# A change to a kernel

A Trainium2 kernel in raw Bass. Each change is traced through the code before it is run; then its result is given, and at the end why.

## The inputs

From the reference program:

~~~python
D_MODEL = 1024
BATCH = 1
SEQ = 1024
DEPTH = 2
PLE_DIM = 256
MIX_WIDTH = D_MODEL
N_EVEN = (DEPTH + 1) // 2
N_ODD = DEPTH // 2
DEEPNORM_ALPHA = (2.0 * DEPTH) ** 0.25
DEEPNORM_BETA = (8.0 * DEPTH) ** -0.25
LN_EPS = 1e-5
RMS_EPS = 1e-6
DN_HEADS = 4
DN_DK = 128
DN_DV = 128
DN_WIDTH = DN_HEADS * DN_DV
DN_QKV = 2 * DN_HEADS * DN_DK + DN_WIDTH
DN_AB = 4 * DN_HEADS
DN_CONV = 5
DN_CHUNK = 64
RK_HEADS = 8
RK_HEAD = 64
RK_WIDTH = RK_HEADS * RK_HEAD
RK_DECAY_LORA = 64
RK_ICLR_LORA = 64
RK_SHIFT = 3 * RK_WIDTH + 2 * RK_DECAY_LORA + RK_ICLR_LORA
RK_GN_EPS = 64e-5
EVEN_SPLITS = [DN_QKV, DN_QKV + DN_AB, DN_QKV + DN_AB + DN_WIDTH, DN_QKV + DN_AB + DN_WIDTH + RK_SHIFT]
EVEN_IN = DN_QKV + DN_AB + DN_WIDTH + RK_SHIFT + RK_WIDTH
RK_SPLITS = [RK_WIDTH, 2 * RK_WIDTH, 3 * RK_WIDTH, 3 * RK_WIDTH + RK_DECAY_LORA, 3 * RK_WIDTH + 2 * RK_DECAY_LORA]
HY_WIDTH = MIX_WIDTH
HY_ORDER = 2
HY_SHORT = 3
HY_EMB = 33
HY_FILTER_WIDTH = 64
HY_TARGET = 1e-2
def setup_inputs(seed=0):
    out = dict(first_inputs(seed))
    for name, value in second_inputs(seed + 1).items():
        if name != "x":
            out[name + "_2"] = value
    return out
def setup_inputs(seed=0):
    import zlib
    import numpy as np
    out = dict(_drawn_inputs(seed))
    spreads = {}
    factors = {'dn_norm': 8.0,
     'rk_w2': 8.0,
     'rk_a0': 8.0,
     'rk_a2': 2.967,
     'rk_k_k': 8.0,
     'rk_k_a': 8.0,
     'rk_r_k': 4.063,
     'rk_ln_w': 8.0,
     'rk_ln_b': 8.0,
     'hy_conv_b': 8.0,
     'hy_ffn_w1': 5.451,
     'hy_ffn_b1': 8.0,
     'hy_ffn_w2': 5.875,
     'hy_ffn_b2': 8.0,
     'hy_ffn_w3': 5.767,
     'hy_ffn_b3': 8.0,
     'hy_ffn_freq': 8.0,
     'hy_ffn_out': 5.511,
     'hy_deltas': 8.0,
     'ple_norm': 4.399,
     'ada_b_2': 3.422,
     'norm1_gain_2': 8.0,
     'mla_q_a_gain_2': 8.0,
     'mla_w_q_b_2': 3.943,
     'mla_kv_a_gain_2': 8.0,
     'mla_q_gain_2': 8.0,
     'mla_k_gain_2': 8.0,
     'nsa_q_gain_2': 8.0,
     'nsa_kc_gain_2': 8.0,
     'nsa_ks_gain_2': 8.0,
     'nsa_kw_gain_2': 8.0,
     'cmp_pos_k_2': 8.0,
     'cmp_w1_k_2': 5.369,
     'cmp_w2_k_2': 5.106,
     'cmp_pos_v_2': 8.0,
     'norm2_gain_2': 8.0}
    for name, (base, spread) in spreads.items():
        noise = np.random.default_rng([zlib.crc32(name.encode()), seed]).standard_normal(out[name].shape)
        drawn = base * np.exp(spread * noise) if base else spread * noise
        out[name] = jnp.asarray(drawn.astype(out[name].dtype))
    for name, factor in factors.items():
        out[name] = (out[name] * factor).astype(out[name].dtype)
    return out
~~~

## The kernel

This version passes the check below. Parts that the changes do not touch are left out, as marked.

~~~python
from contextlib import ExitStack
import numpy as np
import concourse.bass as bass
from concourse import mybir
F32 = mybir.dt.float32
I32 = mybir.dt.int32
F32R = mybir.dt.float32r
BF16 = mybir.dt.bfloat16
ALU = mybir.AluOpType
ACT = mybir.ActivationFunctionType
AX = mybir.AxisListType
ds = bass.ds
T = 1024
D = 1024
P = 128
# ... lines 16 to 27 left out
class Stage:
    def __init__(self, nc, tag):
        self.nc, self.tag, self.sems, self.ctx = nc, tag, [], ExitStack()
    def sb(self, name, shape, dt=F32):
        return self.ctx.enter_context(self.nc.sbuf_tensor(f"{self.tag}_{name}", shape, dt))
    def sb2(self, name, shape):
        with self.nc.sbuf_tensor(f"{self.tag}_{name}_plain", shape, F32) as plain:
# ... lines 35 to 39 left out
        self.sems.append(self.nc.alloc_semaphore(name=f"{self.tag}_{name}"))
# ... lines 41 to 50 left out
class Kept:
    def __init__(self, nc, name, tiles, split=False):
        self.ctx = ExitStack()
        make = lambda part: self.ctx.enter_context(nc.sbuf_tensor(f"kept_{name}{part}", [P, tiles, T], F32))
        self.is_split, self.tiles = split, tiles
        if split:
            self.hi = make("_hi")
            with nc.sbuf_tensor(f"kept_{name}_lo_plain", [P, tiles, T], F32) as plain:
                self.lo_plain = plain
            self.lo = make("_lo")
        else:
            self.t = make("")
    def tile(self, n):
        return self.t[:, ds(n, 1), :].rearrange("p a t -> p (a t)")
    def tile_at(self, n):
# ... lines 66 to 71 stand in the diff
        self.ring = self.ctx.enter_context(nc.sbuf_tensor(f"{tag}_ring", [P, 2, 8, P], F32))
        self.w_in = [nc.alloc_semaphore(name=f"{tag}_first_w{u}") for u in range(2)]
        self.stored = nc.alloc_semaphore(name=f"{tag}_given_stored")
        self.wt = wt
    def free(self):
        self.ctx.close()
class SecondNorm:
    def __init__(self, nc, gains, first_w):
        self.ctx = ExitStack()
        sb = lambda name, *shape: self.ctx.enter_context(nc.sbuf_tensor(f"second_{name}", list(shape), F32))
        self.h, self.ident, self.gain = sb("h", P, 8, T), sb("ident", P, P), sb("gain", P, 2, 8)
        self.inv, self.raw = sb("inv", P, 8), sb("raw", P, 8, P)
        self.gain_in, self.w_in, self.stored = (nc.alloc_semaphore(name=f"second_{n}") for n in ("gain_in", "w_in", "stored"))
        self.gains, self.first_w = gains, first_w
        self.hn = Kept(nc, "hn", 8, split=True)
    def free(self):
        self.hn.free()
        self.ctx.close()
class Chain:
    def __init__(self, eng, sem, base=0):
        self.eng, self.sem, self.base, self.n = eng, sem, base, 0
# ... lines 93 to 106 left out
    def __init__(self, st, kt, wt, split):
        self.kt, self.wt, self.split = kt, wt, split
        self.raw = st.sb("w", [P, 2, kt, P])
        if split:
            self.hi, self.lo = st.sb("w_hi", [P, 2, kt, P]), st.sb("w_lo", [P, 2, kt, P])
            self.upper_done, self.lower_done = st.sem2("w_upper"), st.sem2("w_lower")
        self.w_in = st.sem2("w_in")
    def load(self, sp, i, u, prod, per):
        if self.split:
            sp.wait_ge(self.lower_done[u], i)
        else:
            sp.wait_ge(prod[u], per * i)
        sp.dma_start(self.raw[:, u, :, :], self.wt(2 * i + u)).then_inc(self.w_in[u], 16)
# ... lines 120 to 122 left out
        raw, hi, lo = (t[:, u, :, :].rearrange("p k m -> p (k m)") for t in (self.raw, self.hi, self.lo))
# ... lines 124 to 137 left out
def tiled(ap):
    return ap.rearrange("(k p) t -> p k t", p=P)
# ... lines 140 to 152 left out
    KT = 8
    def __init__(self, st, a, dst, lo, hi, per_turn, room=None):
        self.NB = per_turn
        self.a, self.dst, self.lo, self.count = a, dst, lo, hi - lo
        self.part = 0 if lo == 0 else 1
        self.c, self.silu_c, self.b, self.g, self.one = (st.sb("mod_" + n, [P, m]) for n, m in (
            ("c", 8), ("silu", 8), ("bias", 48), ("gains", 16), ("one", 1)))
        self.w, self.acc = room or (st.sb("mod_w", [P, self.NB, 8, P]), st.sb("mod_acc", [P, hi - lo, P]))
        self.mod = st.sb("mod", [P, 64])
        self.ps = st.ps("mod_ps", [P, H2])
        self.const_in, self.one_set, self.silu_done, self.w_in, self.added, self.prod, self.vec, self.stored = (
            st.sem("mod_" + n) for n in ("const_in", "one_set", "silu_done", "w_in", "added", "prod", "vec", "stored"))
# ... lines 165 to 191 left out
        acc = self.acc[:, ds(i * self.NB, self.NB), :]
# ... lines 193 to 213 left out
class RopeTables(Beside):
    start = 0
    def __init__(self, st, a, c, dst, room=None):
        self.a, self.consts, self.dst = a, c, dst
        self.pi = st.sb("rope_int", [P, T], I32)
        self.pf, self.n, self.z = room or [st.sb("rope_" + x, [P, T]) for x in ("pos", "n", "z")]
        self.cols = st.sb("rope_cols", [P, 4, 3])
        self.const_in, self.vec, self.done, self.stored, self.float_pos = (
            st.sem("rope_" + x) for x in ("const_in", "vec", "done", "stored", "float_pos"))
    def sync_first(self, sp):
        sp.dma_start(self.pi[:, :], self.a["positions"].partition_broadcast(P)).then_inc(self.const_in, 16)
        sp.dma_start(self.cols[:, :, :], self.consts["inv_freq"]).then_inc(self.const_in, 16)
    def vector_first(self, dve):
        dve.wait_ge(self.const_in, 32)
        dve.tensor_copy(self.pf[:, :], self.pi[:, :]).then_inc(self.float_pos, 1)
        dve.wait_ge(self.float_pos, 1)
    def vector_turn(self, dve, i):
        i -= self.start
        if not 0 <= i < 4:
            return
        ch = Chain(dve, self.vec, 9 * i)
        col = lambda j: self.cols[:, ds(i, 1), j:j + 1].rearrange("p a b -> p (a b)")
        z, n = self.z[:, :], self.n[:, :]
        dve.wait_ge(self.stored, 16 * i)
        ch(dve.tensor_scalar(z, self.pf[:, :], col(0), None, ALU.mult))
        ch(dve.tensor_scalar(n, z, 1 / TWO_PI, None, ALU.mult))
        ch(dve.tensor_scalar(n, n, col(1), None, ALU.add))
        ch(dve.tensor_scalar(n, n, MAGIC, MAGIC, ALU.add, ALU.subtract))
        for part in (PI_1, PI_2, PI_3):
            ch(dve.scalar_tensor_tensor(z, n, -part, z, ALU.mult, ALU.add))
        ch(dve.tensor_scalar(z, z, col(2), None, ALU.add))
        ch(dve.tensor_scalar(z, z, PI_BELOW, -PI_BELOW, ALU.min, ALU.max))
    def scalar_turn(self, act, i):
        i -= self.start
        if not 0 <= i < 4:
            return
        act.wait_ge(self.vec, 9 * i + 9)
        act.activation(self.z[:, :], self.z[:, :], ACT.Sin).then_inc(self.done, 1)
        act.wait_ge(self.done, i + 1)
        act.dma_start(self.dst[ds(i, 1)].rearrange("a p t -> (a p) t"), self.z[:, :]).then_inc(self.stored, 16)
    def sync_last(self, sp):
        sp.wait_ge(self.stored, 64)
class Several(Beside):
    def __init__(self, *works):
        self.works = works
# ... lines 259 to 288 left out
def linear(nc, tag, srcs, kt, wt, nt, dst, kind="copy", side=(), side_row=(0, 0), col=None, width=T,
           alpha=1.0, beside=None, split=True, unroll=False):
# ... lines 291 to 471 left out
def norm(nc, tag, src, kt, dst, scale, bias, eps, average, centre=False, gains=None):
# ... lines 473 to 477 left out
        sq = st.sb("sq", [P, 2, T])
# ... lines 479 to 492 left out
        consts = 1 + (len(gains) if gains is not None else 0)
# ... lines 494 to 564 left out
def linear_conv(nc, tag, x, wt, nt, taps, w, dst, bias=False, silu=False, l2=None, shift=False,
# ... lines 566 to 568 left out
    turns = nt // 2
    with Stage(nc, tag) as st:
        weights = Weights(st, 8, wt, True)
        if fill is not None:
            raw = st.sb("raw", [P, 8, T])
# ... lines 574 to 576 left out
        acc = st.sb("acc", [P, 2, T])
# ... lines 578 to 581 left out
            sq, r, rinv, os = (st.sb(n, [P, 2, T]) for n in ("sq", "r", "rinv", "o"))
# ... lines 583 to 589 left out
        ready, per = (out_ready, 1) if l2 else ((silu_done, 1) if silu else (tap, taps))
        consts = 1 + (2 if l2 else 0)
# ... lines 592 to 601 left out
        with nc.Block(no_gpsimd_drain=True) as block:
# ... lines 603 to 739 left out
            def _(pool):
                with pool.Fori(0, turns) as i:
                    extra.gpsimd_turn(pool, i)
                    for u in range(2):
                        pool.wait_ge(ready[u], per * i + per)
                        pool.dma_start(rows(dst, (2 * i + u) * P), last[:, u, :]).then_inc(stored[u], 16)
                for u in range(2):
                    pool.wait_ge(stored[u], 16 * turns)
def bc4(t):
# ... lines 749 to 755 stand in the diff
    NH = 4
    with Stage(nc, tag) as st:
        ident, tri, cap = st.sb("ident", [P, P]), st.sb("tri", [P, 2, P]), st.sb("cap", [P, 2, P])
        ident64, masks = st.sb("ident64", [P, RH]), st.sb("masks", [P, 2, LV, RH])
# ... lines 760 to 768 left out
        first = [st.ps(f"first{d}", [P, NH, P]) for d in range(2)]
        second = [st.ps(f"second{d}", [P, NH, P]) for d in range(2)]
# ... lines 771 to 776 left out
        per = [{n: st.sem(f"{n}{d}") for n in names} for d in range(2)]
        bufs = [{n: st.sb(f"{n}{d}", [P, NH, P]) for n in ("eg", "dt", "kb", "rest", "vn", "vt", "s", "sd", "o")} for d in range(2)]
        turns = [[{n: st.sb(f"{n}{d}{u}", [P, NH, P]) for n in ("ktok", "vb", "kbd", "qd", "pt", "xtf")}
                  for u in range(2)] for d in range(2)]
        ends = [[st.sb(f"ends{d}{u}", [P, 2, NH]) for u in range(2)] for d in range(2)]
        at, x, xt, ys = ([st.sb(f"{n}{d}", [P, NH, RH]) for d in range(2)] for n in ("at", "x", "xt", "ys"))
# ... lines 783 to 787 left out
        early, late = [block(0), block(1)], [block(1), block(0)]
# ... lines 789 to 796 left out
        with nc.Block(no_gpsimd_drain=True) as block_:
            @block_.sync
            def _(sp):
# ... lines 800 to 802 left out
                for c in range(NCH):
                    for d in range(2):
                        s = per[d]
                        if c >= 2:
                            for n in ("v_turned", "k_turned", "qk", "kb", "qd"):
# ... lines 808 to 813 stand in the diff
                    pool.memset(bufs[d]["s"][:, :, :], 0.0).then_inc(zeroed, 1)
                    for u in range(2):
                        pool.memset(turns[d][u]["xtf"][:, :, :], 0.0).then_inc(zeroed, 1)
# ... lines 817 to 956 left out
                    dve.tensor_tensor(turns[d][c % 2]["vb"][:, :, :], first[d][:, :, :], bl4(beta_of(d, c)),
                                      ALU.mult).then_inc(s["v_scaled"], 1)
# ... lines 959 to 1223 left out
                def outputs(d, k):
                    s, b, t = per[d], bufs[d], turns[d][k % 2]
                    pe.wait_ge(s["v_copied"], k + 1)
                    pe.wait_ge(s["v_tail"], k + 1)
                    pe.wait_ge(s["pt"], k + 1)
                    pe.wait_ge(s["qd"], k + 1)
                    for h in range(NH):
                        pe.matmul(second[d][:, h, :], b["s"][:, h, :], t["qd"][:, h, :], start=True, stop=False)
                        mm = pe.matmul(second[d][:, h, :], b["vn"][:, h, :], t["pt"][:, h, :], start=False, stop=True)
                    mm.then_inc(s["out"], 1)
# ... lines 1234 to 1306 left out
RH = 64
RPAIRS = 4
RCH = T // RH
def front(nc, tag, x, fill, wt, a, c, qkv, s_rk, gates, decayed, shared, last_decay):
    C = float(np.exp(-0.5))
    HT = H2
    NB, HB = T // P, HT // P
# ... lines 1314 to 1320 left out
    source = [{"q": 0, "v": 8, "s": 12, "g": 26}[k] + i for k, i in order]
    at = {t: n for n, t in enumerate(order)}
# ... lines 1323 to 1335 left out
    with Stage(nc, tag) as st:
        raw_w, w_hi, w_lo = (st.sb(n, [P, 2, 8, P]) for n in ("w", "w_hi", "w_lo"))
        raw = st.sb("raw", [P, 8, T])
        pre, acc = st.sb("pre", [P, 2, T + 4]), st.sb("acc", [P, 3, T])
# ... lines 1340 to 1382 left out
        with nc.Block(no_gpsimd_drain=True) as block:
            @block.sync
            def _(sp):
                def load(n):
                    if n >= 2:
                        sp.wait_ge(w_lower, n - 1)
                    sp.dma_start(raw_w[:, n % 2, :, :], wt(source[n])).then_inc(w_in[n % 2], 16)
# ... lines 1390 to 1635 left out
            def _(dve):
# ... lines 1637 to 1742 left out
                for n in range(NT):
# ... lines 1744 to 1766 left out
                    if i == 2 and g < NU - 1:
                        scale_keys(g + 1)
# ... lines 1769 to 1775 stand in the diff
    GT = GROUP * RH
    with Stage(nc, tag) as st:
        ident, masks = st.sb("ident", [P, RH]), st.sb("masks", [P, 2, LV, RH])
        strict, incl = st.sb("strict", [P, 2, RH]), st.sb("incl", [P, 2, RH])
        banks = [[st.ps(f"bank{n}{d}", [P, 2 * RPAIRS, RH]) for n in "aydg"] for d in range(2)]
# ... lines 1781 to 1784 left out
        per = [{n: st.sem(f"{n}{d}") for n in names} for d in range(2)]
        given = [[early[:, 7 * d:7 * d + 7, :].rearrange("p n (k t) -> p n k t", k=RPAIRS),
                  st.sb(f"in{d}1", [P, 7, RPAIRS, GT])[:, :, :, :]] for d in range(2)]
        bufs = [{n: st.sb(f"{n}{d}", [P, RPAIRS, RH]) for n in ("x", "ys", "rest", "u", "s", "sd")} for d in range(2)]
        turns = [[{n: st.sb(f"{n}{d}{u}", [P, w * RPAIRS, RH]) for n, w in (("vb", 2), ("kt", 1), ("aa", 2), ("xt", 1))}
                  for u in range(2)] for d in range(2)]
        first, second = slice(0, RPAIRS), slice(RPAIRS, 2 * RPAIRS)
        off = [st.sb(f"off{d}", [P, LV, RPAIRS, RH]) for d in range(2)]
        g = [[st.sb(f"g{d}{u}", [P, 2 * RPAIRS, RH]) for u in range(2)] for d in range(2)]
        def piece(d, i, n):
            j = i % GROUP if d == 0 else GROUP - 1 - i % GROUP
            return given[d][i // GROUP % 2][:, n, :, j * RH:(j + 1) * RH]
        def chunk(d, i):
# ... lines 1798 to 1805 stand in the diff
                        mm = pe.matmul(out[own, h, :], a[own, h, :], b[own, h, :], start=(n == 0), stop=(n == len(terms) - 1))
            return mm
        with nc.Block(no_gpsimd_drain=True) as block:
            @block.sync
            def _(sp):
# ... lines 1811 to 1832 stand in the diff
                pool.wait_ge(const_in, 64)
                for i in range(RCH):
                    for d in range(2):
                        pool.wait_ge(per[d]["aa_ready"], i + 1)
                        pool.wait_ge(per[d]["y_done"], i * LV)
# ... lines 1838 to 1842 left out
            def _(pe):
                pe.wait_ge(const_in, 64)
                pe.wait_ge(state_zeroed, 2)
                one = ident[:, :].unsqueeze(1).to_broadcast([P, RPAIRS, RH])
# ... lines 1847 to 1853 stand in the diff
                    by_head(pe, A[:, first, :], (piece(d, i, 6), one))
                    by_head(pe, A[:, second, :], (piece(d, i, 3), one)).then_inc(s["vb_turned"], 1)
                    by_head(pe, DD[:, first, :], (piece(d, i, 4), one)).then_inc(s["k_turned"], 1)
                def gates(d, i):
                    s, G = per[d], banks[d][3]
                    if i >= 2:
                        pe.wait_ge(s["y_copied"], i - 1)
                    by_head(pe, G[:, first, :], (piece(d, i, 1), piece(d, i, 5)))
                    by_head(pe, G[:, second, :], (piece(d, i, 2), piece(d, i, 5))).then_inc(s["gt"], 1)
                def level_y(d, i, l):
                    s, b = per[d], bufs[d]
                    Y = banks[d][1]
# ... lines 1866 to 1870 left out
                    by_head(pe, Y[:, first, :], (off[d][:, l, :, :], b["x"][:, :, :] if l else one)).then_inc(s["y_done"], 1)
                def level_z(d, i, l):
                    s, b, t = per[d], bufs[d], turns[d][i % 2]
                    A, Y, DD, G = banks[d]
                    pe.wait_ge(s["ys_copied"], i * (LV - 1) + l)
# ... lines 1876 to 1878 left out
                    if l < LV - 1:
                        by_head(pe, DD[:, first, :], (t["xt"], b["ys"]))
                    by_head(pe, A[:, first, :], (b["ys"], t["xt"])).then_inc(s["z_done"], 1)
                def read_state(d, k):
# ... lines 1883 to 1888 stand in the diff
                            ).then_inc(s["read"], 1)
                def solve(d, k):
                    s, b, t = per[d], bufs[d], turns[d][k % 2]
                    G = banks[d][3]
# ... lines 1893 to 1905 stand in the diff
                        if inner:
                            begin(d, i)
                    for d in range(2):
                        if inner:
# ... lines 1910 to 1918 left out
                    for d in range(2):
                        if outer:
                            solve(d, i - 1)
                        if inner:
                            level_z(d, i, 1)
                    for d in range(2):
# ... lines 1925 to 1935 stand in the diff
                                level_z(d, i, l)
            @block.scalar
            def _(act):
                for i in range(RCH + 1):
                    inner, outer, k = i < RCH, i > 0, i - 1
                    for d in range(2):
                        if inner:
                            s, t = per[d], turns[d][i % 2]
                            A, Y, DD, G = banks[d]
                            act.wait_ge(s["vb_turned"], i + 1)
                            if i >= 2:
                                act.wait_ge(s["y_out"], i - 1)
                            act.activation(t["vb"][:, :, :], A[:, :, :], ACT.Copy).then_inc(s["vb_copied"], 1)
                            act.wait_ge(s["k_turned"], i + 1)
                            act.activation(t["kt"][:, :, :], DD[:, first, :], ACT.Copy).then_inc(s["k_copied"], 1)
                    for d in range(2):
                        if outer:
# ... lines 1953 to 1955 left out
                            act.activation(bufs[d]["rest"][:, :, :], banks[d][3][:, first, :], ACT.Copy).then_inc(s["rest"], 1)
                    for l in range(1, LV):
                        for d in range(2):
                            s = per[d]
                            if inner:
                                act.wait_ge(s["y_done"], i * LV + l + 1)
                                act.wait_ge(s["z_done"], i * (LV - 1) + l - 1)
                                act.activation(bufs[d]["ys"][:, :, :], banks[d][1][:, first, :], ACT.Copy).then_inc(s["ys_copied"], 1)
                        for d in range(2):
                            s = per[d]
                            if outer and l == 1:
# ... lines 1967 to 1973 stand in the diff
                                               ACT.Copy).then_inc(s["y_copied"], 1)
            @block.vector
            def _(dve):
                for d in range(2):
                    dve.memset(bufs[d]["s"][:, :, :], 0.0).then_inc(state_zeroed, 1)
                dve.wait_ge(state_zeroed, 2)
                dve.wait_ge(const_in, 64)
                for i in range(RCH + 1):
                    inner, outer, k = i < RCH, i > 0, i - 1
# ... lines 1983 to 2019 left out
                    for l in range(1, LV):
                        for d in range(2):
                            s, b, t = per[d], bufs[d], turns[d][i % 2]
                            A, Y, DD, G = banks[d]
                            if inner:
                                dve.wait_ge(s["z_done"], i * (LV - 1) + l)
                                dve.wait_ge(s["x_ready"], i * XN + 2 * l)
                                if l < LV - 1:
                                    dve.tensor_tensor(b["x"][:, :, :], b["x"][:, :, :], DD[:, first, :],
                                                      ALU.add).then_inc(s["x_ready"], 1)
                                dve.tensor_tensor(t["xt"][:, :, :], t["xt"][:, :, :], A[:, first, :],
# ... lines 2031 to 2037 stand in the diff
                                                  ALU.add).then_inc(s["s_ready"], 1)
def mixer_prefetch(o_dn, gates, shared):
    own = [(3 * t + n, rows(x, t * P)) for t in range(4) for n, x in enumerate((o_dn[0], o_dn[1], gates))]
    return own + [(12, rows(gates, 5 * P)), (13, rows(shared[0], P))]
def mixer_outputs(nc, tag, mix, early, yk, early_in, early_count, gates, shared, c, dn_cols, rk_cols):
    order = ("d0", "d1", "r0", "d2", "r1", "d3", "r2", "r3")
    NT, NB = len(order), T // P
    rk = [m[0] == "r" for m in order]
    tile = [int(m[1]) for m in order]
    before = [sum(rk[:j]) for j in range(NT + 1)]
    place = [{0: (14, 15, 16, 17), 1: (12, 13, 18, 19), 2: (0, 1, 2, 3), 3: (4, 5, 6, 7)}[t] if r else (3 * t, 3 * t + 1, 3 * t + 2)
             for r, t in zip(rk, tile)]
    with Stage(nc, tag) as st:
        st.sems.append(early_in)
        own, sq = st.sb("own", [P, 6, T]), st.sb("sq", [P, 2, T])
# ... lines 2053 to 2259 left out
    for part in (PI_1, PI_2, PI_3):
        ch(dve.scalar_tensor_tensor(z, n, -part, z, ALU.mult, ALU.add))
    ch(dve.tensor_scalar(z, z, TWO_PI * shift, None, ALU.add))
    ch(dve.tensor_scalar(z, z, PI_BELOW, -PI_BELOW, ALU.min, ALU.max))
def hyena_project(nc, tag, x, held, after, w, dst, gate, a, c, pm, inv_norm, mod, rope):
# ... lines 2265 to 2279 stand in the diff
        total = [raw[:, 6 + n, :].rearrange("p (f c) -> p f c", f=2) for n in range(2)]
        angle = raw[:, 7, :]
# ... lines 2282 to 2295 left out
            return {NT + 1: 0, NT + 3: 1, NT + 4: 2, NT + 5: 3}.get(n)
        def units_at(n):
# ... lines 2298 to 2304 stand in the diff
                sp.wait_ge(after.w_in[0], 16)
                sp.dma_start(wc[:, :, :], w).then_inc(taps_in, 16)
                sp.dma_start(feats[:, :], c["feats"]).then_inc(net_in, 16)
                for e in range(2):
                    for t, src in ((w1[:, e, :], a["hy_w1"]), (w23[:, :, e, :], a["hy_w23"]), (cw[e * HW:e * HW + HW, :], a["hy_cols"])):
# ... lines 2310 to 2313 left out
                for j in range(NU):
                    q, k, u = j // PER_Q, j % PER_Q, j % 2
                    sp.wait_ge(plus, j + 1)
                    sp.dma_start(pm[q, 0, k * P:(k + 1) * P, :], s_out[:, u, :]).then_inc(s_stored[u], 16)
# ... lines 2318 to 2336 left out
                def load(n):
                    pool.wait_ge(w_lower[n % 2], n // 2)
                    pool.dma_start(raw_w[:, n % 2, :, :], after.wt(n)).then_inc(w_in[n % 2], 16)
# ... lines 2340 to 2553 left out
def turn(nc, tag, src, c, dst, tables=()):
# ... lines 2555 to 2600 left out
    def __init__(self, eng, sem):
        self.eng, self.sem, self.n = eng, sem, 0
# ... lines 2603 to 2612 left out
        i, turns = 2 * q + 2, [(4 + 2 * q, "turn"), (5 + 2 * q, "turn")] if q < 2 else [None, None]
# ... lines 2614 to 2617 left out
    at = {name: n for n, name in enumerate(order)}
# ... lines 2619 to 2625 left out
        first = zz[:, :, :, :, :].rearrange("p r k f c -> p (r k f c)").rearrange("p (n t) -> p n t", t=T)
# ... lines 2627 to 2639 left out
        def room(sem_wait, name):
            n = at[name]
            if n < 2:
                return
            last = order[n - 2]
            if last[1] == "turn":
                sem_wait(turned, 2 * (last[0] + 1))
            else:
                sem_wait(taken, len([x for x in order[:n - 1] if x[1] != "turn"]))
# ... lines 2649 to 2933 left out
    feats = np.concatenate([t[:, None], np.cos(ang), -np.sin(ang)], axis=1).astype(f)[order]
    times = np.ones((T, 2), f)
    times[:, 0] = -t[order]
    times[0, 1] = 0.0
# ... lines 2938 to 2970 left out
    for kind, count in (("qb", 6), ("kn", 4), ("vm", 4)):
# ... lines 2972 to 2993 left out
    at = {kind_i: s for s, kind_i in enumerate(SLOTS)}
# ... lines 2995 to 3016 left out
        hn, raw, x, ring = ahead.hn, ahead.raw, ahead.h[:, 0:6, :], ahead.h[:, 6:8, :]
        w_hi, w_lo = st.sb("w_hi", [P, 2, 8, P]), st.sb("w_lo", [P, 2, 8, P])
        (plain_hi, cq_hi), (plain_lo, cq_lo) = st.sb2("cq_hi", [P, 6, T]), st.sb2("cq_lo", [P, 6, T])
        ck, xs, sq = st.sb("ck", [P, 2, T]), st.sb("xs", [P, T]), st.sb("sq", [P, T])
# ... lines 3021 to 3028 left out
        acc = plain_lo[:, 2:6, :].rearrange("p a (b m) -> p (a b) m", m=P)
# ... lines 3030 to 3057 left out
                def load(s):
                    n, (kind, i) = turn_of[s], SLOTS[s]
                    sp.wait_ge(lower_done, n)
                    if n == 0:
                        return
                    src = a["w_q_b"][i] if kind == "qb" else a["w_in2"][W_TILE[kind][i]]
                    sp.dma_start(raw[:, 0:depth(s), :], src).then_inc(w_in, 16)
# ... lines 3065 to 3505 left out
        first, n = last_step[u] - len(units[u][3]) + 1, len(units[u][3])
# ... lines 3507 to 3510 left out
    early = [(u, p, blocks, i == len(units[u][4]) - 1) for u in range(2) for i, (p, blocks) in enumerate(units[u][4])]
# ... lines 3512 to 3788 left out
        first = 4 * (u % 2)
# ... lines 3790 to 3793 left out
    def __init__(self, nc):
        self.ctx = ExitStack()
        enter = self.ctx.enter_context
        self.room = enter(nc.sbuf_tensor("att_room", [P, 2, 16, 256], F32))
        self.ident, self.masks = enter(nc.sbuf_tensor("att_ident", [P, P], F32)), enter(nc.sbuf_tensor("att_masks", [P, 4, P], F32))
        self.identb = enter(nc.sbuf_tensor("att_identb", [P, P], BF16))
        self.maskb = enter(nc.sbuf_tensor("att_maskb", [P, 4, P], BF16))
        self.early_in = [nc.alloc_semaphore(name=f"att_early_in{h}") for h in range(2)]
        flat = self.room[:, :, :, :].rearrange("p m l c -> p (m l c)")
        self.q = flat[:, 0:4 * T].rearrange("p (h t) -> p h t", t=T)
        self.k = [flat[:, (4 + x) * T:(5 + x) * T] for x in range(2)]
    def load_queries(self, sp, q, k, qn, ksw, g, h, sem):
        cols = slice(h * H2, h * H2 + H2)
        heads = qn.rearrange("(h d) t -> d h t", d=64)
# ... lines 3808 to 3812 left out
    def free(self):
        self.ctx.close()
# ... lines 3815 to 3844 left out
        w1 = [share.room[:, m, :, :] for m in range(2)]
        w2 = [st.sb(f"w2{m}", [P, 2, 64]) for m in range(2)]
        pos = [st.sb(f"pos{m}", [P, 16]) for m in range(2)]
        pc, hid = st.sb("pc", [P, 4]), st.sb("hid", [P, 4, N2])
        av, ro, g, cs = st.sb("avg", [64, 64]), st.sb("rot", [64, 64]), st.sb("gain", [64, 1]), st.sb("cs", [64, 2, T])
        kc, sq, rt, ri, xn, xc, kn = (st.sb(n, [64, N2]) for n in ("kc", "sq", "r", "ri", "xn", "xc", "kn"))
# ... lines 3851 to 3862 left out
        po, side = st.ps("po", [P, 2, H2]), st.ps("side", [P, H2])
# ... lines 3864 to 4278 left out
    for part in range(2):
        SLOTS += [("gu", 22 * part + n) for n in range(22)] + [("dn", 8 * part + n) for n in range(8)]
    NS = len(SLOTS)
    at = {x: s for s, x in enumerate(SLOTS)}
# ... lines 4283 to 4286 left out
        raw = st.sb("w", [P, 16, P])
# ... lines 4288 to 4290 left out
        side, ya, yb = (st.sb(n, [P, 2, T]) for n in ("side", "ya", "yb"))
# ... lines 4292 to 4314 left out
                def load(s):
                    kind, n = SLOTS[s]
                    alone = deep(s) == 11 or (s >= 1 and deep(s - 1) == 11)
                    sp.wait_ge(lower_done, s if alone else max(s - 1, 0))
                    sp.wait_ge(tapped, gus(s) if alone else gus(max(s - 1, 0)))
                    src = {"mg": lambda: a["w_o2"][n], "wo": lambda: a["w_out2"][n], "gu": lambda: a["w_gu"][n],
                           "dn": lambda: a["w_down"][n % 8][:, 11 * (n // 8):11 * (n // 8) + 11, :]}[kind]()
                    sp.dma_start(raw_of(s), src).then_inc(w_in[s % 2], 16)
# ... lines 4323 to 4602 left out
    first = np.where(np.arange(P)[None] > q, 0, NEG)
# ... lines 4604 to 4618 left out
    parts = np.split(w, np.cumsum([768, 256, 32, 512, 128, 128, 128, 128, 128, 128, 24, 1024]), axis=1)
# ... lines 4620 to 4657 left out
    x2, low = dram("x2", D, T), dram("low", D, T)
# ... lines 4659 to 4693 left out
    qkv, ab, gate, rk, rgate = np.split(w, [1536, 1552, 2064, 3792], axis=1)
# ... lines 4695 to 4702 left out
    dn = g("dn_norm").reshape(P, 1, 1)
# ... lines 4704 to 4716 left out
def kernel(**inputs):
# ... lines 4718 to 4720 left out
    given = {**first_layout(inputs), **second_layout(inputs), **{"c_" + k: v for k, v in {**constants(), **more_constants()}.items()}}
# ... lines 4722 to 4730 left out
def build(nc, a, out):
# ... lines 4732 to 4734 left out
    mod, rope = dram("mod", P, 64), dram("rope", 4, P, T)
    h, ahead = first_block(nc, a, c, dram, mod, rope)
    second_block(nc, a, c, dram, h, ahead, mod, rope, out)
def first_block(nc, a, c, dram, mod, rope):
    s_rk, qkv, gates = dram("s_rk", 14 * P, T), dram("qkv", 12 * P, T), dram("gates1", 8 * P, T)
    o_dn = [dram(f"o_dn{d}", 512, T) for d in range(2)]
    decayed, shared = [dram(f"decayed{d}", 6, 512, T) for d in range(2)], dram("rk_shared", 3, 512, T)
    with nc.sbuf_tensor("last_decay", [P, 2, RPAIRS, RCH], F32) as last_decay:
# ... lines 4743 to 4754 stand in the diff
        h = block_end(nc, a, c, dram, 0, a["xT"], mix, held, after)
        xv, gate = dram("xv", 24 * P, T), dram("gate2", 8 * P, T)
        pm, inv_norm = dram("pm", 4, 2, T, H2), dram("inv_norm", 4, P, 4)
        hyena_project(nc, "oproj", mix, held, after, a["hy_conv"], xv, gate, a, c, pm, inv_norm, mod, rope)
# ... lines 4759 to 4764 left out
def block_end(nc, a, c, dram, n, x, mix, held=None, after=None, ahead=None):
    KT = 8
    wt = lambda name, m: a[f"{name}{n}"][ds(m, 1)].rearrange("a p k m -> (a p) k m")
    h = dram(f"h{n}", D, T)
    with Stage(nc, f"be{n}") as st:
        avg, ident = st.sb("avg", [P, P]), ahead.ident if ahead else st.sb("ident", [P, P])
        ln_g, ln_b, ple_g = (st.sb(m, [P, KT]) for m in ("ln_g", "ln_b", "ple_g"))
        if held:
            hi, lo, e_sq = mix.hi, mix.lo, mix.lo_plain
# ... lines 4774 to 4781 stand in the diff
        X0 = 0 if held else KT
        w = after.ring if after else st.sb("w", [P, 2, KT, P])
        w_hi, w_lo = (st.sb(m, [P, 2, KT, P]) for m in ("w_hi", "w_lo"))
# ... lines 4785 to 4789 left out
        mix_in = [st.sem(f"mix_in{k}") for k in range(KT)]
# ... lines 4791 to 4806 left out
                def load(g):
                    if g >= 2:
                        sp.wait_ge(w_lower, g - 1)
                    name = ("w_out", "ple_w", "ple_gate")[g // 8]
                    sp.dma_start(w[:, g % 2, 0:depth(g), :], wt(name, g % 8)).then_inc(w_in[g % 2], 16)
# ... lines 4812 to 5067 left out
~~~

## The check

Each version is built for the chip and then run in the instruction-level simulator with its race detector on. The run must end, and the outputs must be finite and agree with the reference within bounds. A version can fail by a data race, a semaphore race, a deadlock, NaN or inf, wrong values, a read of memory that it has not written, or a refusal by the build. The simulator fills memory that was never written with NaN and refuses most reads of bytes that still belong to an earlier tile.

## Change 1, to the kernel above

~~~diff
--- before.py
+++ after.py
@@ -66,6 +66,17 @@
         return self.t[:, n, :]
     def free(self):
         self.ctx.close()
+class Held:
+    def __init__(self, low, high):
+        self.parts = low, high
+    def tiles(self, n, count):
+        low, high = self.parts
+        return low.t[:, n:n + count, :] if n < low.tiles else high.t[:, n - low.tiles:n - low.tiles + count, :]
+    def tile_at(self, n):
+        return self.tiles(n, 1).rearrange("p a t -> p (a t)")
+    def free(self):
+        for part in reversed(self.parts):
+            part.free()
 class Following:
     def __init__(self, nc, tag, wt):
         self.ctx = ExitStack()
@@ -749,7 +760,7 @@
     return t.unsqueeze(1).to_broadcast([P, 4, P])
 def bl4(t):
     return t.unsqueeze(2).to_broadcast([P, 4, P])
-def delta_net(nc, tag, qkv, ab, a_log, dt_bias, consts, dst):
+def delta_net(nc, tag, qkv, ab, a_log, dt_bias, consts, dst, begun, begun_from, begun_in):
     NCH = T // P
     LV = 6
     XN = 2 * LV + 1
@@ -808,6 +819,10 @@
                                 sp.wait_ge(s[n], c - 1)
                         sp.dma_start(kv[d][c % 2][:, :, :], tiled(qkv)[:, :, chunk(d, c) * P:chunk(d, c) * P + P]
                                      ).then_inc(s[f"kv_in{c % 2}"], 16)
+                    if c >= 1:
+                        for slot in (2 * c - 2, 2 * c - 1):
+                            d, n = slot // 7, slot % 7
+                            sp.dma_start(begun.tile_at(slot).rearrange("p (k t) -> p k t", k=RPAIRS), begun_from(d, n)).then_inc(begun_in[d], 16)
             @block_.gpsimd
             def _(pool):
                 for d in range(2):
@@ -1769,7 +1784,12 @@
                     if i == 2 and g < NU:
                         scans(g, 1)
                 length_scale(NT - 4, 1)
-def rwkv(nc, tag, decayed, shared, last_decay, consts, early, yk, early_in, prefetch):
+def first_group(decayed, shared):
+    def source(d, n):
+        at = 0 if d == 0 else T - 4 * RH
+        return tiled(decayed[d][n] if n < 6 else shared[2])[:, :, at:at + 4 * RH]
+    return source
+def rwkv(nc, tag, decayed, shared, last_decay, consts, early, yk, early_in, prefetch, begun_in):
     LV = 6
     XN = 2 * LV - 1
     GROUP = 4
@@ -1798,8 +1818,8 @@
             return i if d == 0 else RCH - 1 - i
         def pairs(t):
             return t.unsqueeze(1).to_broadcast([P, RPAIRS, RH])
-        def by_head(pe, out, *terms):
-            for h in range(RPAIRS):
+        def by_head(pe, out, *terms, heads=range(RPAIRS)):
+            for h in heads:
                 for n, (a, b) in enumerate(terms):
                     for e in range(2):
                         own = slice(RH * e, RH * e + RH)
@@ -1811,22 +1831,24 @@
                 for a, b in ((ident[:, :], consts["ident64"]), (masks[:, :, :, :], consts["masks64"]),
                              (strict[:, :, :], consts["strict_half"]), (incl[:, :, :], consts["incl64"])):
                     sp.dma_start(a, b).then_inc(const_in, 16)
-                def load(q):
-                    for d in range(2):
-                        if q >= 2:
-                            sp.wait_ge(per[d]["y_out"], GROUP * (q - 1))
-                        at = GT * (q if d == 0 else RCH // GROUP - 1 - q)
-                        split = lambda x: x.rearrange("n (k p) t -> p (n k) t", p=P)[:, :, at:at + GT]
-                        to = given[d][q % 2].rearrange("p n k t -> p (n k) t")
-                        sp.dma_start(to[:, 0:24, :], split(decayed[d])).then_inc(per[d][f"in{q % 2}"], 16)
-                        sp.dma_start(to[:, 24:28, :], split(shared[2:3])).then_inc(per[d][f"in{q % 2}"], 16)
-                load(0)
-                load(1)
-                for q in range(2, RCH // GROUP):
-                    load(q)
+                def piece_in(q, d, n):
+                    at = GT * (q if d == 0 else RCH // GROUP - 1 - q)
+                    source = decayed[d][n] if n < 6 else shared[2]
+                    sp.dma_start(given[d][q % 2][:, n, :, :], tiled(source)[:, :, at:at + GT]).then_inc(per[d][f"in{q % 2}"], 16)
+                def paced(first_level, j):
+                    sp.wait_ge(per[0]["y_done"], first_level + j)
+                for q in range(1, RCH // GROUP):
+                    begun = GROUP * (q - 1) * LV
+                    for n in range(7):
+                        for d in range(2):
+                            if q >= 2 and n == 0:
+                                sp.wait_ge(per[d]["y_out"], GROUP * (q - 1))
+                            paced(begun + 4, 2 * n + d)
+                            piece_in(q, d, n)
                 for d in range(2):
                     sp.wait_ge(per[d]["y_out"], RCH - GROUP)
-                for slot, source in prefetch:
+                for j, (slot, source) in enumerate(prefetch):
+                    paced((RCH - GROUP) * LV + 4, j)
                     sp.dma_start(early[:, slot, :], source).then_inc(early_in, 16)
             @block.gpsimd
             def _(pool):
@@ -1847,7 +1869,10 @@
                 def begin(d, i):
                     s = per[d]
                     A, Y, DD, G = banks[d]
-                    pe.wait_ge(s[f"in{i // GROUP % 2}"], 32 * (i // GROUP // 2 + 1))
+                    if i < GROUP:
+                        pe.wait_ge(begun_in[d], 112)
+                    else:
+                        pe.wait_ge(s[f"in{i // GROUP % 2}"], 112 * ((i // GROUP + 1) // 2))
                     pe.wait_ge(s["x_ready"], i * XN)
                     by_head(pe, Y[:, first, :], (piece(d, i, 1), piece(d, i, 0)))
                     by_head(pe, Y[:, second, :], (piece(d, i, 2), piece(d, i, 0))).then_inc(s["aa"], 1)
@@ -1883,6 +1908,7 @@
                     s, b, t = per[d], bufs[d], turns[d][k % 2]
                     G = banks[d][3]
                     pe.wait_ge(s["s_ready"], k)
+                    pe.wait_ge(s["y_copied"], k)
                     pe.wait_ge(s["vb_copied"], k + 1)
                     pe.wait_ge(s["g_ready"], min(k + 2, RCH))
                     by_head(pe, G[:, first, :], (piece(d, k, 0), b["s"]), (t["aa"][:, second, :], t["vb"][:, first, :])
@@ -1893,13 +1919,18 @@
                     pe.wait_ge(s["rest"], k + 1)
                     pe.wait_ge(s["x_ready"], (k + 1) * XN)
                     by_head(pe, G[:, second, :], (t["xt"], b["rest"])).then_inc(s["u_done"], 1)
-                def outputs(d, k):
+                def state_terms(d, k):
                     s, b, t = per[d], bufs[d], turns[d][k % 2]
-                    G, gk = banks[d][3], g[d][k % 2]
                     pe.wait_ge(s["u_copied"], k + 1)
-                    by_head(pe, G[:, first, :], (t["vb"][:, second, :], b["u"]), (t["kt"], t["vb"][:, first, :]))
-                    by_head(pe, G[:, second, :], (b["s"], piece(d, k, 5)), (b["u"], gk[:, first, :]),
-                            (t["vb"][:, first, :], gk[:, second, :])).then_inc(s["y_out"], 1)
+                    by_head(pe, banks[d][3][:, first, :], (t["vb"][:, second, :], b["u"]), (t["kt"], t["vb"][:, first, :]))
+                def outputs(d, k, heads):
+                    s, b, t = per[d], bufs[d], turns[d][k % 2]
+                    gk = g[d][k % 2]
+                    mm = by_head(pe, banks[d][3][:, second, :], (b["s"], piece(d, k, 5)), (b["u"], gk[:, first, :]),
+                                 (t["vb"][:, first, :], gk[:, second, :]), heads=heads)
+                    if heads[-1] == RPAIRS - 1:
+                        mm.then_inc(s["y_out"], 1)
+                FILL = {3: [(0, range(0, 3))], 4: [(0, range(3, 4)), (1, range(0, 2))], 5: [(1, range(2, 4))]}
                 for i in range(RCH + 1):
                     inner, outer = i < RCH, i > 0
                     for d in range(2):
@@ -1925,11 +1956,15 @@
                         if inner:
                             level_y(d, i, 2)
                         if outer:
-                            outputs(d, i - 1)
+                            state_terms(d, i - 1)
                     if inner:
                         for d in range(2):
                             level_z(d, i, 2)
-                        for l in range(3, LV):
+                    for l in range(3, LV):
+                        if outer:
+                            for d, heads in FILL[l]:
+                                outputs(d, i - 1, heads)
+                        if inner:
                             for d in range(2):
                                 level_y(d, i, l)
                             for d in range(2):
@@ -1967,7 +2002,7 @@
                                 act.wait_ge(s["u_done"], k + 1)
                                 act.wait_ge(s["y_out"], k)
                                 act.activation(bufs[d]["u"][:, :, :], banks[d][3][:, second, :], ACT.Copy).then_inc(s["u_copied"], 1)
-                            if outer and l == 3:
+                            if outer and l == 4 + d:
                                 act.wait_ge(s["y_out"], k + 1)
                                 act.wait_ge(s["s_ready"], k + 1)
                                 act.activation(yk[:, d, :, chunk(d, k) * RH:(chunk(d, k) + 1) * RH], banks[d][3][:, second, :],
@@ -2031,7 +2066,7 @@
                                                   ALU.add).then_inc(s["x_ready"], 1)
                         for d in range(2):
                             s, b = per[d], bufs[d]
-                            if outer and l == 2:
+                            if outer and l == 4 + d:
                                 dve.wait_ge(s["s_decayed"], k + 1)
                                 dve.wait_ge(s["y_out"], k + 1)
                                 dve.tensor_tensor(b["s"][:, :, :], b["sd"][:, :, :], banks[d][3][:, first, :],
@@ -2265,15 +2300,15 @@
     NT, NW, TAPS, HW = 24, 32, 3, 64
     NU, PER_Q, FIRST = 32, 8, 6
     with Stage(nc, tag) as st:
-        room = lambda n, count: held.t[:, n:n + count, :]
+        room = held.tiles
         raw_w, w_hi, w_lo = after.ring, st.sb("w_hi", [P, 2, 8, P]), st.sb("w_lo", [P, 2, 8, P])
-        raw, acc, hid, z = room(8, 8), room(0, 2), held.tile_at(5), held.tile_at(6)
+        raw, acc, hid, z = room(14, 8), room(0, 2), held.tile_at(5), held.tile_at(6)
         pre = st.sb("pre", [P, 2, T + 2])
         wc = st.sb("taps", [P, NT, TAPS + 1])
-        feats, w1, w23 = held.t[0:33, 2, :], st.sb("w1", [33, 2, HW]), st.sb("w23", [HW, 2, 2, HW])
+        feats, w1, w23 = held.tile_at(2)[0:33, :], st.sb("w1", [33, 2, HW]), st.sb("w23", [HW, 2, 2, HW])
         cw, wo = st.sb("cols", [P, 4]), room(3, 2).rearrange("p n (f c) -> p (n f) c", c=H2)
-        delta, times = room(16, 4).rearrange("p n (f c) -> p n f c", f=2), st.sb("times", [P, 2, 8])
-        s_out, d_out = (held.tile_at(n).rearrange("p (f c) -> p f c", f=2) for n in (7, 20))
+        delta, times = room(8, 4).rearrange("p n (f c) -> p n f c", f=2), st.sb("times", [P, 2, 8])
+        s_out, d_out = (held.tile_at(n).rearrange("p (f c) -> p f c", f=2) for n in (7, 12))
         one, nrm = st.sb("one", [P, 1]), st.sb("nrm", [P, 4])
         halves = lambda t: t.rearrange("p n (f c) -> p n f c", f=2)
         env, h, mag = (halves(raw[:, 2 * n:2 * n + 2, :]) for n in range(3))
@@ -2298,7 +2333,7 @@
             return range(2 * (n - FIRST), 2 * (n - FIRST) + 2) if FIRST <= n < FIRST + NU // 2 else ()
         modulation = Modulation(st, a, mod, 0, 16, 8, room=(raw.rearrange("p n (k m) -> p n k m", m=P),
                                                           room(5, 2).rearrange("p n (k m) -> p (n k) m", m=P)))
-        tables = RopeTables(st, a, c, rope, room=[held.tile_at(n) for n in (16, 17, 18)])
+        tables = RopeTables(st, a, c, rope, room=[held.tile_at(n) for n in (8, 9, 10)])
         with nc.Block(no_gpsimd_drain=True) as block:
             @block.sync
             def _(sp):
@@ -4743,12 +4778,15 @@
         x = Kept(nc, "x", 8, split=True)
         front(nc, "front", x, a["xT"], lambda n: a["even_w"][n], a, c, qkv, s_rk, gates, decayed, shared, last_decay)
         x.free()
-        delta_net(nc, "dn", qkv, s_rk[13 * P + 64:13 * P + 80], a["dn_a_log"], a["dn_dt_bias"], c, o_dn)
-        held = Kept(nc, "held", 22)
-        early, yk = held.t[:, 0:14, :], held.t[:, 14:22, :].rearrange("p (d k) t -> p d k t", d=2)
+        begun = Kept(nc, "begun", 14)
+        begun_in = [nc.alloc_semaphore(name=f"begun_in{d}") for d in range(2)]
+        delta_net(nc, "dn", qkv, s_rk[13 * P + 64:13 * P + 80], a["dn_a_log"], a["dn_dt_bias"], c, o_dn,
+                  begun, first_group(decayed, shared), begun_in)
+        held = Held(begun, Kept(nc, "held", 8))
+        early, yk = held.tiles(0, 14), held.tiles(14, 8).rearrange("p (d k) t -> p d k t", d=2)
         early_in = nc.alloc_semaphore(name="early_in")
         prefetch = mixer_prefetch(o_dn, gates, shared)
-        rwkv(nc, "rk", decayed, shared, last_decay, c, early, yk, early_in, prefetch)
+        rwkv(nc, "rk", decayed, shared, last_decay, c, early, yk, early_in, prefetch, begun_in)
         mix = Kept(nc, "mix", 8, split=True)
         mixer_outputs(nc, "mo", mix, early, yk, early_in, 16 * len(prefetch), gates, shared, c, a["dn_cols"], a["rk_out_cols"])
         after = Following(nc, "oproj", lambda n: a["odd_w"][n])
@@ -4774,8 +4812,8 @@
         else:
             hi, lo, e_sq = ahead.hn.hi, ahead.hn.lo, ahead.hn.lo_plain
         if held:
-            res, e, side, sq = (held.t[:, lo_:lo_ + n_, :] for lo_, n_ in ((0, KT), (KT, KT), (2 * KT, 2), (2 * KT + 2, 2)))
-            acc = held.tile_at(2 * KT + 4)
+            res, e, side, sq = (held.tiles(at, count) for at, count in ((0, KT), (14, KT), (KT, 2), (KT + 2, 2)))
+            acc = held.tile_at(KT + 4)
         else:
             res, e = st.sb("res", [P, KT, T]), ahead.h
             side, sq, acc = st.sb("side", [P, 2, T]), st.sb("sq", [P, 2, T]), st.sb("acc", [P, T])
~~~

### Trace

1. Hunks in order.
 - `Held` joins two `Kept` rooms: tiles 0–13 low, 14–21 high.
 - `delta_net` takes `begun`, `begun_from`, `begun_in`. Its sync loop adds DMAs into `begun`.
 - `first_group` gives the DRAM sources.
 - `rwkv`: `by_head` gains `heads`, loads go piece by piece and paced, and `begin` waits on new counts.
 - `rwkv` PE: `read_state` waits on `y_copied`; `outputs` splits into `state_terms` and a per-head part spread by `FILL` over levels 3–5.
 - ACT's y copy and DVE's state update move to level `4 + d`.
 - `hyena_project` and `block_end` renumber tiles of the held room, which `first_block` now builds as a `Held`.

2. The added DMAs: `for slot in (2 * c - 2, 2 * c - 1)` with NCH = 8. c=1 gives slots 0 and 1, c=4 gives 6 and 7, c=7 gives 12 and 13. All 14 are written once. Slot 6 is (d 0, n 6) and slot 7 is (1, 0), seven DMAs per direction, so `begun_in[d]` ends at 7·16 = 112. `begin` waits for exactly 112, the full count, so the out-of-order completion that the Trainium skill's DMA page describes does no harm.

3. Do shape and place match? `begun.tile_at(slot)` is [128, 1024], viewed as [128, 4, 256]. The source `tiled(...)[:, :, at:at + 256]` is [128, 4, 256], at column 0 for d=0 and 768 for d=1. `piece_in` with q=0 would give 256·0 and 256·3. `given[d][0]` is `early[:, 7 * d:7 * d + 7, :]` with k=4, and `early` is `held.tiles(0, 14)`, that is `begun.t`. The same bytes are meant. The loop's reuse of `d` and `n` is harmless, since each outer loop resets them.

4. Are the sources ready? `decayed` and `shared` are outputs of `front`, which has returned before `delta_net`. Its closing store waits are left out.

5. Space: `begun` is 14·4 KiB = 56 KiB, now live through `delta_net`. The visible tiles there include 36 KiB of `bufs` and 48 KiB of `turns`; some declarations are left out, so no total can be formed. In `rwkv`, 56 + 32 KiB equals the old 22 tiles.

6. Later groups. q=1 adds 7·16 to `in1`; q=2 puts 112 on `in0`; q=3 brings `in1` to 224. The wait `112 * ((i // GROUP + 1) // 2)` gives 112, 112 and 224 for groups 1, 2 and 3. Can q=3 increments satisfy group 1's wait? They are issued only after `y_out` ≥ 8 for both directions, which PE raises after group 1's wait.

7. Pacing against deadlock: `paced` asks for `y_done[0]` ≥ 24(q-1)+4+j, j up to 13. q=1 tops out at 17, and PE needs the data at turn 4, after 24. q=2 tops out at 41 against 48, q=3 at 65 against 72. q=2 also needs `y_out` ≥ 4, raised in turn 4. The prefetch has 12 + 2 = 14 entries and reaches 76 + 13 = 89 of a total 96. Its overwrite of `early` follows `y_out` ≥ 12 for both d, when group 2, the last user of buffer 0, is done. All these waits can be met.

8. Split outputs. `FILL` gives d=0 heads 0–2 at level 3 and head 3 at level 4; d=1 heads 0–1 at level 4 and 2–3 at level 5. Each direction covers four heads, and `heads[-1] == RPAIRS - 1` is true once each. PE matmuls complete in program order by the Trainium skill's TensorE page, so one increment suffices. `start` clears written-bits of the bank in the quadrants written, but every head finishes all its terms before the next begins, the e halves use different quadrants, and other calls between write other banks. No open group loses bits.

9. Bank G, turn i with k = i-1. `state_terms` writes the first half after `u_copied` ≥ k+1, so ACT's read of u is over; the read of `rest` precedes `solve`, which waits on it. `outputs` then writes the second half. DVE reads the first half only after `y_out` ≥ k+1, and ACT the second only after both `y_out` and `s_ready` ≥ k+1. So PE, DVE and ACT take turns on the bank.

10. What about the next writer? `gates(d, i+1)` waits for `y_copied` ≥ i, meaning chunk i-1 is copied, hence also updated. At turn 16 there are no gates, so `read_state(d, 15)` would write G first; the new `y_copied` ≥ 15 holds it until chunk 14 is out. For k=0 the wait is for zero.

11. Does the later read collide with recycled operands? `vb` for turn i+1 reuses the buffer of chunk i-1; ACT waits `y_out` ≥ i there, which is chunk i-1 finished, and `kt` follows on ACT. `g` follows `gates` and thus `y_copied`. `u` is rewritten after `y_out` ≥ k. `s` is rewritten after `y_out` ≥ k+1.

12. Cycle check at level 4: PE issues head 3 of d=0, then `level_y`, and `level_z` needs ACT's ys copies. ACT makes both ys copies before its y copy, then waits for `s_ready`. DVE does both level-4 additions, then the d=0 update, which waits for `s_decayed` and `y_out`. ACT continues to level 5. At level 5 d=1's heads 2–3 precede `level_y`; DVE needs `z_done` of level 5, which needs ACT's level-5 ys copies, placed ahead of its y copy. At i=16 only the outer parts run, and `FILL` now stands outside `inner`. No loop forms. The producer of `s_decayed` is left out.

13. Tile renumbering. Old tiles 8–15 become 14–21, 16–19 become 8–11, and 20 becomes 12, in both `hyena_project` and `block_end`: raw (14,8), delta (8,4), tables 8–10, d_out 12; e (14,8), side (8,2), sq (10,2), acc 12. No requested range crosses 13/14, so `tiles` always returns one room's slice. `feats` is `tile_at(2)[0:33, :]`, as before in shape. Could a left-out line still name `held.t`? None printed does.

14. `begun_in` is not in any printed stage's `sems`, so nothing printed clears it between its increments and its wait. `early` and `yk` are plain slices, and `Held.free` releases high before low, in stack order.

15. No fault was found. The riskiest new access is the cross-stage fill of `begun`, consumed in `rwkv`; `pe.wait_ge(begun_in[d], 112)` closes it. Next is the delayed reading of bank G, closed by `read_state`'s `y_copied` wait and ACT's `s_ready` wait. Remaining doubt is space in `delta_net` and left-out lines. The forecast is that it will pass.

Verdict before the run: it passes the check (chance of passing: 84 in 100).

### Result

The version passed the check. It also gave the right result on a Trainium2 chip.

## Why change 1 passed

A near version read memory that it had not written, or went out of bounds:

~~~text
RuntimeError: Attempt to read data for sbuf tensor kept_held (id: 128) accessed memory that's potentially conflicting with
  - kept_begun (line 54, 
~~~

From that version to this one:

~~~diff
--- before.py
+++ after.py
@@ -67,4 +67,15 @@
     def free(self):
         self.ctx.close()
+class Held:
+    def __init__(self, low, high):
+        self.parts = low, high
+    def tiles(self, n, count):
+        low, high = self.parts
+        return low.t[:, n:n + count, :] if n < low.tiles else high.t[:, n - low.tiles:n - low.tiles + count, :]
+    def tile_at(self, n):
+        return self.tiles(n, 1).rearrange("p a t -> p (a t)")
+    def free(self):
+        for part in reversed(self.parts):
+            part.free()
 class Following:
     def __init__(self, nc, tag, wt):
@@ -2290,13 +2301,13 @@
     NU, PER_Q, FIRST = 32, 8, 6
     with Stage(nc, tag) as st:
-        room = lambda n, count: held.t[:, n:n + count, :]
+        room = held.tiles
         raw_w, w_hi, w_lo = after.ring, st.sb("w_hi", [P, 2, 8, P]), st.sb("w_lo", [P, 2, 8, P])
-        raw, acc, hid, z = room(8, 8), room(0, 2), held.tile_at(5), held.tile_at(6)
+        raw, acc, hid, z = room(14, 8), room(0, 2), held.tile_at(5), held.tile_at(6)
         pre = st.sb("pre", [P, 2, T + 2])
         wc = st.sb("taps", [P, NT, TAPS + 1])
-        feats, w1, w23 = held.t[0:33, 2, :], st.sb("w1", [33, 2, HW]), st.sb("w23", [HW, 2, 2, HW])
+        feats, w1, w23 = held.tile_at(2)[0:33, :], st.sb("w1", [33, 2, HW]), st.sb("w23", [HW, 2, 2, HW])
         cw, wo = st.sb("cols", [P, 4]), room(3, 2).rearrange("p n (f c) -> p (n f) c", c=H2)
-        delta, times = room(16, 4).rearrange("p n (f c) -> p n f c", f=2), st.sb("times", [P, 2, 8])
-        s_out, d_out = (held.tile_at(n).rearrange("p (f c) -> p f c", f=2) for n in (7, 20))
+        delta, times = room(8, 4).rearrange("p n (f c) -> p n f c", f=2), st.sb("times", [P, 2, 8])
+        s_out, d_out = (held.tile_at(n).rearrange("p (f c) -> p f c", f=2) for n in (7, 12))
         one, nrm = st.sb("one", [P, 1]), st.sb("nrm", [P, 4])
         halves = lambda t: t.rearrange("p n (f c) -> p n f c", f=2)
@@ -2323,5 +2334,5 @@
         modulation = Modulation(st, a, mod, 0, 16, 8, room=(raw.rearrange("p n (k m) -> p n k m", m=P),
                                                           room(5, 2).rearrange("p n (k m) -> p (n k) m", m=P)))
-        tables = RopeTables(st, a, c, rope, room=[held.tile_at(n) for n in (16, 17, 18)])
+        tables = RopeTables(st, a, c, rope, room=[held.tile_at(n) for n in (8, 9, 10)])
         with nc.Block(no_gpsimd_drain=True) as block:
             @block.sync
@@ -4772,7 +4783,6 @@
         delta_net(nc, "dn", qkv, s_rk[13 * P + 64:13 * P + 80], a["dn_a_log"], a["dn_dt_bias"], c, o_dn,
                   begun, first_group(decayed, shared), begun_in)
-        begun.free()
-        held = Kept(nc, "held", 22)
-        early, yk = held.t[:, 0:14, :], held.t[:, 14:22, :].rearrange("p (d k) t -> p d k t", d=2)
+        held = Held(begun, Kept(nc, "held", 8))
+        early, yk = held.tiles(0, 14), held.tiles(14, 8).rearrange("p (d k) t -> p d k t", d=2)
         early_in = nc.alloc_semaphore(name="early_in")
         prefetch = mixer_prefetch(o_dn, gates, shared)
@@ -4803,6 +4813,6 @@
             hi, lo, e_sq = ahead.hn.hi, ahead.hn.lo, ahead.hn.lo_plain
         if held:
-            res, e, side, sq = (held.t[:, lo_:lo_ + n_, :] for lo_, n_ in ((0, KT), (KT, KT), (2 * KT, 2), (2 * KT + 2, 2)))
-            acc = held.tile_at(2 * KT + 4)
+            res, e, side, sq = (held.tiles(at, count) for at, count in ((0, KT), (14, KT), (KT, 2), (KT + 2, 2)))
+            acc = held.tile_at(KT + 4)
         else:
             res, e = st.sb("res", [P, KT, T]), ahead.h
~~~

The place where it could most easily break is the hand-over of the prefetched first group from `delta_net` to `rwkv`. The DMAs write `begun.tile_at(slot)`, and `rwkv` reads those bytes as `given[d][0]`, a view of `early`. This holds because `held = Held(begun, Kept(nc, "held", 8))` keeps the `begun` allocation alive, so `early = held.tiles(0, 14)` is `begun.t` itself. `begun_in[d]` then reaches 7·16 = 112 and `pe.wait_ge(begun_in[d], 112)` orders the read.

The near version instead ran `begun.free()` and then made `Kept(nc, "held", 22)`, with `early` a slice of the new tensor. It presumably landed on the same bytes, but as another tensor. The message says just this: a read for `kept_held` met memory "potentially conflicting with" `kept_begun`. The instruction is not named; likely it is PE's first read of a `piece` in `begin`. The deciding rule comes from the check and the message: the simulator refuses most reads through one tile of bytes that were written under another. The renumbering in `hyena_project` and `block_end` follows from the two rooms, since no range may cross tiles 13 and 14.

On a chip the near version would probably have read the intended bytes if the addresses agreed; that is not run.

The trace in hindsight. Step 3 decided it: `early` is `begun.t`, so the same bytes are read under the name that wrote them; step 2's count of 112 and step 13's ranges complete it. Step 9 says "PE, DVE and ACT take turns on the bank"; the waits bear this out: DVE's update of chunk k waits for `y_out`, which follows `u_copied`, ACT's y copy waits for `s_ready`, and ACT's next u copy follows `read_state`'s wait for `s_ready`, so it stands. Recounts agree: pacing tops 17, 41 and 65 against 24, 48 and 72, prefetch 89 of 96.

Step 6 is false in one detail: the first piece of q=3 for d=0 is issued after `y_out` ≥ 8 of direction 0 alone, because each direction's wait stands before its own first piece. Its conclusion holds, since the `in1` counts are kept per direction. Steps 4, 5 and 12 rested on left-out lines: `front`'s closing waits, the space in `delta_net` and the producer of `s_decayed`; step 13 left unseen uses of `held.t` open. The pass settles these for this build and run.

To carry over. When a buffer filled in one stage is read in a later one, check that the read goes through the same live allocation that was written, not a new tensor expected at the same address, and that renumbered ranges stay inside one part.
